# A change to a kernel

A Trainium2 kernel in raw Bass. Each change is traced through the code before it is run; then its result is given, and at the end why.

## The inputs

From the reference program:

~~~python
D_MODEL = 1024
BATCH = 1
SEQ = 512
DEPTH = 1
CHUNK = 64
N_META = 16
Q_BLOCK = 128
D_MIX = D_MODEL
FOX_HEADS = 8
FOX_HEAD_DIM = 64
FOX_WIDTH = FOX_HEADS * FOX_HEAD_DIM
HG_HEADS = 4
HG_EXPAND = 128
HG_HEAD_V = (D_MIX - FOX_WIDTH) // HG_HEADS
HG_K = HG_HEADS * HG_EXPAND
HG_V = HG_HEADS * HG_HEAD_V
D_FF = -(-8 * D_MODEL // (3 * 256)) * 256
EPS = 1e-6
MASK_VALUE = -1e30
LOG_F_MIN = -30.0
IN_SIZES = (FOX_WIDTH, FOX_WIDTH, FOX_WIDTH, FOX_HEADS, HG_K, HG_K, HG_V, HG_V)
IN_COLS = sum(IN_SIZES)
DEPTH_2 = 2
CONV_WIDTH = 3
D_CONV = D_MODEL
N_RET_HEADS = 4
RET_QK_DIM = 256
RET_V_DIM = 512
D_RET_QK = N_RET_HEADS * RET_QK_DIM
D_RET_V = N_RET_HEADS * RET_V_DIM
ROPE_BASE = 10000.0
RMS_EPS = 1e-6
GN_EPS = 1e-5
D_IN = 4 * D_CONV + 2 * D_RET_QK + 2 * D_RET_V + 2 * D_MODEL
_drawn_inputs = setup_inputs
def setup_inputs(seed=0):
    out = dict(first_inputs(seed))
    for name, value in second_inputs(seed + 1).items():
        if name != "x":
            out[name + "_2"] = value
    return out
def setup_inputs(seed=0):
    import zlib
    import numpy as np
    out = dict(_drawn_inputs(seed))
    spreads = {}
    factors = {'hgrn_norm_w': 2.788, 'conv_b_2': 3.374}
    for name, (base, spread) in spreads.items():
        noise = np.random.default_rng([zlib.crc32(name.encode()), seed]).standard_normal(out[name].shape)
        drawn = base * np.exp(spread * noise) if base else spread * noise
        out[name] = __import__('jax').numpy.asarray(drawn.astype(out[name].dtype))
    for name, factor in factors.items():
        out[name] = (out[name] * factor).astype(out[name].dtype)
    return out
~~~

## The kernel

This version passes the check below. Parts that the changes do not touch are left out, as marked.

~~~python
from contextlib import ExitStack
import concourse.bass as bass
from concourse import mybir
F32 = mybir.dt.float32
F32R = mybir.dt.float32r
BF16 = mybir.dt.bfloat16
I32 = mybir.dt.int32
ALU = mybir.AluOpType
ACT = mybir.ActivationFunctionType
AX = mybir.AxisListType
P = 128
D = 1024
KT = D // P
META = 16
SEQ = 512
L = META + SEQ
XT = SEQ // P
FF = 2816
FT = FF // P
HEADS = 4
EPS = 1e-6
GN_EPS = 1e-5
F_MIN = 9.357622968840175e-14
LEVELS = 7
Q_IN, Q_OUT, Q_FF, Q_DOWN, Q_B2 = 0, 7, 9, 20, 26
Q_HEAD, Q_CONV, Q_MERGE, Q_WO, Q_LAYER = 4, 16, 24, 30, 32
QUADS = Q_B2 + 2 * Q_LAYER
A_OUT, A_FF, A_DOWN, A_B2 = 14, 18, 40, 44
A_HEAD, A_CONV, A_MERGE, A_WO, A_LAYER = 10, 40, 56, 68, 72
V_MIX, V_FFN, V_FINAL, V_HNORM, V_LB, V_PRE, V_POST = 0, 8, 16, 24, 25, 29, 45
V_CW, V_CB, V_GN, V_BIAS = 61, 109, 125, 157
V_EPS = V_BIAS + 2 * 4 * Q_LAYER
V_COLS = V_EPS + 2
KEYS = [(0, META)] + [(META + P * i, META + P * (i + 1)) for i in range(XT)]
def build(nc, io):
    with ExitStack() as ctx:
        def sb(name, shape, dt=F32, scope=ctx):
            return scope.enter_context(nc.sbuf_tensor(name, shape, dt))
        def sem(name):
            return ctx.enter_context(nc.semaphore(name))
# ... lines 41 to 49 left out
        sq = sb("sq", [P, 2, L])
        ssum = sb("ssum", [P, L])
        rstd = sb("rstd", [P, L])
        meta2 = sb("meta2", [P, KT, META])
        ea = sb("ea", [P, 2, L])
        mix = ExitStack()
        proj = sb("proj", [P, 28, L], F32, mix)
# ... lines 57 to 65 left out
        gl, sgq, vt = (sb("hg_" + n, [P, L], F32, hg) for n in ("g", "sgq", "vt"))
        vn = sb("hg_vn", [P, 5, P], F32, hg)
# ... lines 68 to 74 left out
        act_carrier = sb("hg_act_carrier", [P, 1], F32, hg)
# ... lines 76 to 112 left out
        rh = sb("rh", [P, 4, L], F32R, ret)
# ... lines 114 to 116 left out
        om = sb("om", [P, 4, META], F32, ret)
        rl = sb("rl", [P, 4, L], F32R, ret)
# ... lines 119 to 128 left out
        ps = ctx.enter_context(nc.psum_tensor("ps", [P, 8, 512], F32))
        raw_full = [sem(f"raw_full{i}") for i in range(4)]
        hi_ready, lo_ready = sem("hi_ready"), sem("lo_ready")
        panel_done = sem("panel_done")
        half_done = sem("half_done")
        acc_free = [sem(f"acc_free{i}") for i in range(2)]
# ... lines 135 to 145 left out
        wff_hi, wff_lo, ff_psum, ff_abs, ff_ln, cum_ready = (sem(n) for n in (
            "wff_hi", "wff_lo", "ff_psum", "ff_abs", "ff_ln", "cum_ready"))
# ... lines 148 to 151 left out
        hg_sig, hg_f, hg_g, hg_vt, hg_vpsum, hg_vn, hg_exp_in, hg_exp_out = (sem("hg_" + n) for n in (
            "sig", "f_ready", "g_ready", "vt_ready", "v_psum", "v_nat", "exp_in", "exp_out"))
# ... lines 154 to 158 left out
        hg_kl, hg_gate = sem("hg_k_ready"), sem("hg_gate_ready")
# ... lines 160 to 163 left out
        osq_ready = sem("osq_ready")
# ... lines 165 to 168 left out
        def full(t):
            return t.rearrange("p (a b) -> p a b", a=2)
        def seq(t):
            return t[:, META:L].rearrange("p (a b) -> p a b", a=2)
        def acc(slot, n=L):
            return ps[:, 2 * slot:2 * slot + 2, 0:n // 2]
        def col(c, width=1):
            return vec[:, bass.ds(c, width)]
        def tile(t, i):
            return t[:, bass.ds(i, 1), :].rearrange("p a b -> p (a b)")
        def scores(b):
            return ps[:, 2 * b:2 * b + 2, :].rearrange("p a b -> p (a b)")[:, 240:240 + L]
        def bias(quad, s):
            return col(4 * quad + (s + V_BIAS - 4 * Q_B2))
# ... lines 183 to 201 left out
        def _(pool):
# ... lines 203 to 221 left out
            def split_low(q, s):
                pool.wait_ge(hi_ready, 4 * q + (s + 1))
                nc.gpsimd.tensor_tensor(wl[:, s % 2, :], raw[:, s, :], wh[:, s % 2, :].bitcast(F32),
                                        ALU.subtract).then_inc(lo_ready, 1)
# ... lines 226 to 230 left out
            for dst, src in zip(staged_sel, (io["sel"][:, 0:4 * P], io["sel"][:, 4 * P:8 * P])):
                pool.dma_start(dst, src).then_inc(fox_loaded, 16)
            pool.dma_start(sq[:, 1, 0:P], io["causal"]).then_inc(fox_loaded, 16)
            with pool.Fori(0, HEADS) as hd:
                for s in range(4):
                    for l in (2 * s, 2 * s + 1):
                        pool.wait_ge(hg_exp_out, (LEVELS + 1) * hd + (l + 1))
                        if l >= 2:
                            pool.wait_ge(hg_s, LEVELS * hd + (l - 1))
                        nc.gpsimd.tensor_tensor(kl[:, l % 2, :], sgq[:, META:L], ek[:, l % 2, :],
                                                ALU.mult).then_inc(hg_kl, 1)
                    split_low(hd + 3 + (s + 2) // 4, (s + 2) % 4)
            for s in (2, 3):
# ... lines 244 to 248 left out
            for dst, name in ((cos, "cos"), (sin, "sin"), (decx, "decx"), (decm, "decm")):
                pool.dma_start(dst[:], io[name]).then_inc(tables_loaded, 16)
            pool.memset(mean_g[:], 1.0 / (4 * P)).then_inc(consts_set, 1)
            with pool.Fori(0, 2) as lay:
# ... lines 253 to 255 left out
                for k in range(4):
                    pool.wait_ge(post_ready, 4 * lay + (k + 1))
                    nc.gpsimd.tensor_tensor(h[:, 2 * k + 1, :], h[:, 2 * k + 1, :], y[:, 2 * k + 1, :],
                                            ALU.add).then_inc(h_odd, 1)
        @block.scalar
        def _(act):
            def split_ahead(quad, s):
                s2 = (s + 2) % 4
                act.wait_ge(raw_full[s2], 16 * quad + 16 * (1 + (s + 2) // 4))
                act.wait_ge(panel_done, 4 * quad + (s + 1))
                nc.scalar.activation(wh[:, s2 % 2, :], raw[:, s2, :], ACT.Copy).then_inc(hi_ready, 1)
            def split_value(index, slot, dst, vindex=None, c0=0):
                act.wait_ge(val_ready, (index if vindex is None else vindex) + 1)
                nc.scalar.activation(dst, val[:, slot, c0:L], ACT.Copy).then_inc(valhi_ready, 1)
            def squares(first, tile0=None):
                for k in range(KT):
                    if tile0 is not None:
                        act.wait_ge((h_even, h_odd)[k % 2], tile0 + (k // 2 + 1))
                    elif k % 2 == 0:
                        act.wait_ge(h_loaded[k // 2], 32 if k == 0 else 16)
                    act.wait_ge(sq_free, first + (k + 1))
                    nc.scalar.activation(sq[:, k % 2, :], h[:, k, :], ACT.Square).then_inc(sq_ready, 1)
            eps, gn_eps = col(V_EPS), col(V_EPS + 1)
            def take_root(nth, eps, c0=0):
                act.wait_ge(meansq_ready, nth + 1)
                view = seq if c0 else full
                nc.scalar.activation(view(rstd[:]), acc(2, L - c0), ACT.Sqrt, bias=eps).then_inc(root_ready, 1)
            squares(0)
            act.wait_ge(small_loaded, 16 * 5)
            nc.scalar.activation(wffh[:], wff_raw, ACT.Copy).then_inc(wff_hi, 1)
            take_root(0, eps)
            for s in range(2):
                act.wait_ge(raw_full[s], 16)
                nc.scalar.activation(wh[:, s, :], raw[:, s, :], ACT.Copy).then_inc(hi_ready, 1)
            for k in range(KT):
                split_value(k, k % 2, uh[:, k, :])
# ... lines 292 to 299 left out
            act.drain()
            nc.scalar.activation(ct, ct, ACT.Ln, bias=1.0).then_inc(ff_ln, 1)
            def evacuate(s, dst):
                nc.scalar.activation(full(dst), acc(s % 2), ACT.Copy).then_inc(acc_free[s % 2], 1)
            with act.Fori(0, 3) as q:
                for s in range(4):
                    split_ahead(q, s)
                    evacuate(s, tile(proj, 4 * q + (12 + s)))
            def head_sigmoids(hd):
                nc.scalar.activation(gl[:], tile(proj, hd + 16), ACT.Sigmoid, scale=-1.0)
                nc.scalar.activation(sgq[:], tile(proj, hd + 12), ACT.Sigmoid).then_inc(hg_sig, 1)
            act.drain()
            head_sigmoids(0)
            with act.Fori(0, HEADS) as hd:
                act.wait_ge(hg_f, hd + 1)
                nc.scalar.activation(gl[:], gl[:], ACT.Ln).then_inc(hg_g, 1)
                act.wait_ge(hg_min, hd + 1)
                nc.scalar.activation(em[:], em[:], ACT.Exp).then_inc(hg_mout, 1)
                for s, first in enumerate((24, 0, 4, 8)):
                    for l in (2 * s, 2 * s + 1):
                        act.wait_ge(hg_exp_in, (LEVELS + 1) * hd + (l + 1))
                        nc.scalar.activation(eq[:, l % 2, :], eq[:, l % 2, :], ACT.Exp)
                        nc.scalar.activation(ek[:, l % 2, :], ek[:, l % 2, :], ACT.Exp).then_inc(hg_exp_out, 1)
                    split_ahead(hd + 3, s)
                    evacuate(s, tile(proj, hd + first))
                act.wait_ge(hg_kl, (LEVELS + 1) * hd + (LEVELS + 1))
                nc.scalar.activation(act_carrier[:], eps, ACT.Copy)
                nc.scalar.activation(ea[:, 0, :], tile(proj, hd + 24), ACT.Sigmoid).then_inc(hg_gate, 1)
                head_sigmoids(hd + 1)
                act.wait_ge(hg_o, hd + 1)
                nc.scalar.activation(sq[:, 0, 0:SEQ], ps[:, 6, :], ACT.Square).then_inc(hg_sq, 1)
                act.wait_ge(hg_ss, hd + 1)
                nc.scalar.activation(rstd[:, 0:SEQ], ps[:, 7, :], ACT.Sqrt, bias=eps).then_inc(hg_root, 1)
            act.wait_ge(val_ready, 8 + HEADS)
            for k in range(HEADS):
                nc.scalar.activation(uh[:, 4 + k, META:L], proj[:, 24 + k, META:L], ACT.Copy)                    .then_inc(valhi_ready, 1)
            with act.Fori(0, 4) as hp:
                for n in range(8):
                    b, i = n % 2, n % 4
                    nk = KEYS[i + 1][1]
                    act.wait_ge(negmax_ready, 8 * hp + (n + 1))
                    act.wait_ge(probsT_psum, 8 * hp + (n + 1))
                    act.wait_ge(heads_ready, 8 * hp + (n + 1))
                    nc.scalar.activation(probs[:, b, 0:nk], scores(b)[:, 0:nk], ACT.Exp,
# ... lines 344 to 353 left out
            with act.Fori(0, 11) as r:
                for s in range(4):
                    split_ahead(r + Q_FF, s)
                    if s % 2 == 0:
                        nc.scalar.activation(seq(ea[:, s // 2, :]), acc(0, SEQ), ACT.Sigmoid).then_inc(sig_ready, 1)
                    else:
                        j = s // 2
# ... lines 361 to 365 left out
            with act.Fori(0, 2) as lay:
# ... lines 367 to 372 left out
                with act.Fori(0, HEADS) as hd:
                    quad = 4 * hd + quad0
                    it = 4 * lay + hd
                    for s in range(4):
                        split_ahead(quad, s)
                        act.wait_ge(ret_used, 8 * it + (s + 1))
                        nc.scalar.activation(full(kq[:, s, :]), acc(s % 2), ACT.Identity,
                                             bias=bias(quad, s)).then_inc(acc_free[s % 2], 1)
                    for s in range(4):
                        split_ahead(quad + 1, s)
                        if s >= 2:
                            act.wait_ge(vt_psum, 4 * it + (s - 1))
                        nc.scalar.activation(full(vraw[:, s % 2, :]), acc(s % 2), ACT.Identity,
                                             bias=bias(quad + 1, s)).then_inc(acc_free[s % 2], 1)
                    for s in range(4):
                        split_ahead(quad + 2, s)
                        nc.scalar.activation(full(zg[s]), acc(s % 2), ACT.Sigmoid,
                                             bias=bias(quad + 2, s)).then_inc(sig_ready, 1)
                        if s == 1:
                            act.wait_ge(v_centred, it + 1)
                            nc.scalar.activation(rvh[0:META, 0, :], rvn[0:META, 0, :], ACT.Copy)
                            nc.scalar.activation(rvh[:, 1:4, :], rvn[:, 1:4, :], ACT.Copy).then_inc(vh_ready, 1)
                            for t, (ka, kb) in enumerate(KEYS[:4]):
                                act.wait_ge(sd_ready, 5 * it + (t + 1))
                                part = (slice(0, kb - ka), t, slice(ka, L))
                                nc.scalar.activation(sdh[part], sd[part], ACT.Copy).then_inc(sh_ready, 1)
                    for s in range(4):
                        split_value(i0 + 4 * hd + (8 + s), s % 2, rh[:, s, :], v0 + 4 * hd + (8 + s))
                        nc.scalar.activation(sq[:, s % 2, 0:META], om[:, s, :], ACT.Square)
                        nc.scalar.activation(sq[:, s % 2, META:L], ps[:, 4 + s, :], ACT.Square).then_inc(osq_ready, 1)
                    for s in range(4):
                        act.wait_ge(half_done, 4 * it + (s + 1))
                        act.wait_ge(ret_used, 8 * it + (2 * s + 1))
                        nc.scalar.activation(full(kq[:, 2 * s % 4, :]), acc(0), ACT.Copy).then_inc(acc_free[0], 1)
                        act.drain().then_inc(ret_ready, 1)
                        split_ahead(quad + 3, s)
                        act.wait_ge(ret_used, 8 * it + (2 * s + 2))
                        nc.scalar.activation(full(kq[:, 2 * s % 4 + 1, :]), acc(1), ACT.Copy).then_inc(acc_free[1], 1)
                        act.drain().then_inc(ret_ready, 1)
                        if s == 0:
                            take_root(6 * lay + hd + 4, gn_eps)
                with act.Fori(0, KT) as j:
                    quad = quad0 + Q_CONV + j
                    for s in range(4):
                        split_ahead(quad, s)
# ... lines 418 to 424 left out
                with act.Fori(0, 2) as r:
                    quad = quad0 + Q_MERGE + 3 * r
                    for n in range(12):
# ... lines 428 to 432 left out
                        if m == 0:
                            nc.scalar.activation(full(dst), acc(n % 2), ACT.Copy).then_inc(acc_free[n % 2], 1)
                        else:
                            nc.scalar.activation(full(dst), acc(n % 2), ACT.Sigmoid,
                                                 bias=bias(quad + n // 4, n % 4)).then_inc(acc_free[n % 2], 1)
                for k in range(KT):
                    act.wait_ge(y_ready, 8 * lay + (k + 3))
                    nc.scalar.activation(uh[:, k, :], y[:, k, :], ACT.Copy).then_inc(valhi_ready, 1)
                with act.Fori(0, 2) as r:
                    for s in range(4):
                        split_ahead(quad0 + Q_WO + r, s)
                        if s == 0:
                            act.wait_ge(vallo_ready, i0 + 40)
                        nc.scalar.activation(full(tile(y, 4 * r + s)), acc(s % 2), ACT.Copy)\
                            .then_inc(acc_free[s % 2], 1)
                take_root(6 * lay + 8, eps)
        @block.vector
        def _(dve):
            v = nc.vector
            def low_part(index, slot, dst, hi, c0=0):
                dve.wait_ge(valhi_ready, index + 1)
                v.tensor_tensor(dst, val[:, slot, c0:L], hi.bitcast(F32), ALU.subtract).then_inc(vallo_ready, 1)
                dve.drain()
            def inv_rms(nth, c0=0):
                dve.wait_ge(root_ready, nth + 2)
                v.reciprocal(rstd[:, c0:L], rstd[:, c0:L])
                dve.drain()
            def add_square(t, c0=0):
                t = t[:, c0:L]
                v.tensor_tensor(sq[:, 0, c0:L], t, t, ALU.mult)
                dve.drain()
                v.tensor_tensor(ssum[:, c0:L], ssum[:, c0:L], sq[:, 0, c0:L], ALU.add)
            def apply_norm(index, nth, src, wcol, c0):
                inv_rms(nth, c0)
                for k in range(KT + 1):
                    if k < KT:
                        v.scalar_tensor_tensor(val[:, k % 2, c0:L], src[:, k, c0:L], wcol(k), rstd[:, c0:L],
                                               ALU.mult, ALU.mult).then_inc(val_ready, 1)
                    if k >= 1:
                        low_part(index + (k - 1), (k - 1) % 2, ul[:, k - 1, c0:L], uh[:, k - 1, c0:L], c0)
# ... lines 473 to 476 left out
            apply_norm(0, 0, h, lambda k: col(V_MIX + k), 0)
            dve.wait_ge(ff_ln, 1)
            v.scalar_tensor_tensor(cz, cz, 0.0, ct, ALU.min, ALU.subtract)
            dve.wait_ge(consts_set, 2)
# ... lines 481 to 502 left out
            def head_start(hd):
                qh, kin = tile(proj, hd + 12), tile(proj, hd + 16)
                dve.wait_ge(hg_sig, hd + 1)
                v.tensor_scalar(kin, gl[:], lb1[:, bass.ds(hd, 1)], None, ALU.mult)
                dve.drain()
                v.tensor_scalar(gl[:], kin, -1.0, 1.0, ALU.mult, ALU.add)
                dve.drain()
                v.tensor_scalar(gl[:], gl[:], F_MIN, None, ALU.max).then_inc(hg_f, 1)
                v.tensor_copy(vt[:], tile(proj, hd + 20)).then_inc(hg_vt, 1)
                v.scalar_tensor_tensor(qh, qh, float(P) ** -0.5, sgq[:], ALU.mult, ALU.mult)
                dve.drain()
                v.tensor_copy(sgq[:], kin)
            head_start(0)
            with dve.Fori(0, HEADS) as hd:
                lev = (LEVELS + 1) * hd
                qh, kin = tile(proj, hd + 12), tile(proj, hd + 16)
                v.memset(amat[:], 0.0)
                dve.wait_ge(hg_vpsum, hd + 1)
                v.tensor_copy(vn[:, 1:5, :], ps[:, 4, :].rearrange("p (a b) -> p a b", a=4))
                v.tensor_copy(vn[0:META, 0, :], ps[0:META, 5, 0:P]).then_inc(hg_vn, 1)
                dve.wait_ge(hg_g, hd + 1)
                v.tensor_tensor_scan(pm[:], ones[:, 0:META], gl[:, 0:META], 0.0, ALU.mult, ALU.add)
                dve.drain()
                v.tensor_tensor(em[:], pm[:, META - 1:META].broadcast_to([P, META]), pm[:],
                                ALU.subtract).then_inc(hg_min, 1)
                def exponents(l):
                    b = l % 2
                    if l == 0:
                        v.tensor_tensor(eq[:, b, :], gl[:, META:L], odd[:], ALU.mult)
                        dve.drain()
                        v.tensor_scalar(ek[:, b, :], eq[:, b, :], -1.0, None, ALU.mult).then_inc(hg_exp_in, 1)
                        return
                    v.tensor_tensor_scan(eq[:, b, :], resets[:, l - 1, :], gl[:, META:L], 0.0, ALU.mult, ALU.add)
                    dve.drain()
                    w = 2 ** l
                    e3 = eq[:, b, :].rearrange("p (n b) -> p n b", b=w)
                    v.tensor_tensor(ek[:, b, :].rearrange("p (n b) -> p n b", b=w),
                                    e3[:, :, w - 1:w].broadcast_to([P, SEQ // w, w]), e3,
                                    ALU.subtract).then_inc(hg_exp_in, 1)
                exponents(0)
                dve.wait_ge(hg_mout, hd + 1)
                v.tensor_tensor(km[:], kin[:, 0:META], em[:], ALU.mult).then_inc(hg_km, 1)
                for l in range(LEVELS + 2):
                    b = l % 2
                    if l <= LEVELS:
                        if l < LEVELS:
                            if l >= 1:
                                dve.drain()
                                dve.wait_ge(hg_kl, lev + l)
                            exponents(l + 1)
                        dve.wait_ge(hg_exp_out, lev + (l + 1))
                        if l >= 2:
                            dve.wait_ge(hg_s, LEVELS * hd + (l - 1))
                        v.tensor_tensor(ql[:, b, :], qh[:, META:L], eq[:, b, :], ALU.mult).then_inc(hg_q, 1)
                    if 1 <= l <= LEVELS:
                        m = l - 1
                        dve.drain()
                        dve.wait_ge(hg_s, LEVELS * hd + l)
                        v.memset(carrier[:, m:m + 1], 0.0)
                        v.copy_predicated(amat.rearrange("p (a b) -> p a b", a=XT),
# ... lines 563 to 575 left out
                dve.drain()
                dve.wait_ge(hg_gate, hd + 1)
                v.tensor_tensor(ea[:, 0, :], tile(proj, hd + 24), ea[:, 0, :], ALU.mult)
                head_start(hd + 1)
# ... lines 580 to 583 left out
                dve.drain()
                v.tensor_tensor(tile(proj, hd + 24)[:, META:L], ot, ea[:, 0, META:L], ALU.mult).then_inc(val_ready, 1)
                dve.drain().then_inc(hg_inv, 1)
            dve.wait_ge(fox_loaded, 48)
# ... lines 588 to 596 left out
            dve.drain()
            def fox_step(hp, n, first=False):
                if n == 0:
                    v.tensor_copy(qs[:], tile(proj, hp))
# ... lines 601 to 652 left out
            with dve.Fori(0, 11) as r:
                for s in range(4):
                    j = s // 2
                    if s % 2 == 0:
                        dve.wait_ge(sig_ready, 2 * r + (j + 1))
                        v.tensor_tensor(seq(gs[:]), acc(0, SEQ), seq(ea[:, j, :]), ALU.mult).then_inc(acc_free[0], 1)
                        dve.drain()
                    else:
                        dve.wait_ge(panel_done, 4 * r + (4 * Q_FF + s + 1))
                        v.tensor_tensor(seq(val[:, j, :]), acc(1, SEQ), seq(gs[:]), ALU.mult).then_inc(acc_free[1], 1)
                        dve.drain().then_inc(val_ready, 1)
                        low_part(2 * r + (24 + j), j, tile(gl_, 2 * r + j), tile(gh, 2 * r + j), META)
            v.memset(ssum[:], 0.0)
            with dve.Fori(0, 2) as r:
                for t in range(4):
                    dve.wait_ge(panel_done, 12 * r + (4 * Q_DOWN + 3 * t + 3))
                    x = seq(tile(h, 4 * r + t))
                    v.tensor_tensor(x, acc(t % 2, SEQ), x, ALU.add).then_inc(acc_free[t % 2], 1)
                    dve.drain()
                    add_square(tile(h, 4 * r + t), c0=META)
# ... lines 673 to 678 left out
            with dve.Fori(0, 2) as lay:
# ... lines 680 to 684 left out
                with dve.Fori(0, HEADS) as hd:
# ... lines 686 to 688 left out
                    for n, dst in enumerate((kr, qr)):
                        dve.wait_ge(acc_free[0], a0 + (n + 2))
                        dve.wait_ge(acc_free[1], a0 + (n + 2))
                        x1, x2 = kq[:, 2 * n, :], kq[:, 2 * n + 1, :]
                        v.tensor_tensor(r1[:], x1, cos[:], ALU.mult)
# ... lines 694 to 699 left out
                        dve.drain()
                        v.tensor_tensor(dst[:, 1, :], r1[:], r2[:], ALU.add).then_inc(rope_ready, 1)
                        dve.drain()
                    def silu(s):
                        dve.wait_ge(sig_ready, 24 * lay + 4 * hd + (22 + s + 1))
                        v.scalar_tensor_tensor(full(zg[s]), acc(s % 2), bias(quad + 2, s), full(zg[s]),
                                               ALU.add, ALU.mult).then_inc(acc_free[s % 2], 1)
                    for j in range(4):
                        dve.wait_ge(vt_psum, 4 * it + (j + 1))
                        v.tensor_copy(rvn[:, 1:5, P * j:P * j + P], ps[:, 4, :].rearrange("p (a b) -> p a b", a=4))
                        v.tensor_copy(rvn[0:META, 0, P * j:P * j + P], ps[0:META, 5, 0:P]).then_inc(vn_ready, 1)
# ... lines 711 to 722 left out
                    silu(1)
                    dve.wait_ge(s_psum, 5 * it + 1)
                    dm = decm[:, bass.ds(hd, 1), :].rearrange("p a b -> p (a b)")
                    v.tensor_tensor(sd[0:META, 0, META:L], ps[0:META, 6, :], dm[:, META:L], ALU.mult)
                    v.tensor_tensor(sd[0:META, 0, 0:META], ps[0:META, 7, 0:META], dm[:, 0:META],
                                    ALU.mult).then_inc(sd_ready, 1)
                    for i in range(XT):
                        w = SEQ - P * i
                        dx = decx[:, bass.ds(hd, 1), :].rearrange("p a b -> p (a b)")
                        dve.wait_ge(s_psum, 5 * it + (i + 2))
                        v.tensor_tensor(sd[:, i + 1, META + P * i:L], ps[:, 4 + i % 2, 0:w], dx[:, 0:w],
                                        ALU.mult).then_inc(sd_ready, 1)
                    dve.drain()
                    dve.wait_ge(vh_ready, it + 1)
                    v.tensor_tensor(rvl[0:META, 0, :], rvn[0:META, 0, :], rvh[0:META, 0, :].bitcast(F32), ALU.subtract)
                    v.tensor_tensor(rvl[:, 1:4, :], rvn[:, 1:4, :], rvh[:, 1:4, :].bitcast(F32), ALU.subtract)
                    for t, (ka, kb) in enumerate(KEYS[:4]):
                        dve.wait_ge(sh_ready, 4 * it + (t + 1))
                        part = (slice(0, kb - ka), t, slice(ka, L))
                        v.tensor_tensor(sdl[part], sd[part], sdh[part].bitcast(F32), ALU.subtract)
                    dve.drain().then_inc(parts_ready, 1)
                    silu(2)
                    silu(3)
                    dve.wait_ge(o_psum_m, it + 1)
                    v.tensor_copy(om[:], ps[:, 7, 0:4 * META].rearrange("p (a b) -> p a b", a=4))\
                        .then_inc(om_ready, 1)
                    dve.drain()
                    for j in range(4):
                        gain = col(16 * lay + 4 * hd + (V_GN + j))
                        v.scalar_tensor_tensor(val[:, j % 2, 0:META], om[:, j, :], gain, zg[j][:, 0:META],
                                               ALU.mult, ALU.mult)
                        dve.wait_ge(o_psum, 4 * it + (j + 1))
                        out = ps[:, 4 + j, :]
                        v.scalar_tensor_tensor(val[:, j % 2, META:L], out, gain, zg[j][:, META:L],
                                               ALU.mult, ALU.mult).then_inc(val_ready, 1)
                        low_part(i0 + 4 * hd + (8 + j), j % 2, rl[:, j, :], rh[:, j, :])
                        if j:
                            dve.wait_ge(osq_ready, 4 * it + (j + 1))
                            v.tensor_tensor(ssum[:], sq[:, 0, :] if j == 1 else ssum[:], sq[:, j % 2, :], ALU.add)
                            dve.drain()
                    dve.drain().then_inc(ssum_ready, 1)
                    inv_rms(6 * lay + hd + 4)
                    for s in range(8):
                        dve.wait_ge(ret_ready, 8 * it + (s + 1))
                        v.tensor_tensor(kq[:, s % 4, :], kq[:, s % 4, :], rstd[:], ALU.mult)
                        dve.drain()
                        v.tensor_tensor(y[:, s, :], y[:, s, :], kq[:, s % 4, :], ALU.add).then_inc(ret_used, 1)
                with dve.Fori(0, KT) as j:
                    quad = quad0 + Q_CONV + j
                    a0 = A_LAYER * lay + 2 * j + (A_B2 + A_CONV)
                    dve.wait_ge(acc_free[0], a0 + 2)
                    dve.wait_ge(panel_done, 4 * quad + 2)
                    v.memset(cu[:, 0:2], 0.0)
                    v.scalar_tensor_tensor(full(cu[:, 2:L + 2]), acc(1), bias(quad, 1), full(eh[:]),
                                           ALU.add, ALU.mult).then_inc(acc_free[1], 1)
                    dve.drain()
                    cw = 24 * lay + j + V_CW
# ... lines 780 to 784 left out
                    dve.drain()
                    dve.wait_ge(panel_done, 4 * quad + 3)
                    v.scalar_tensor_tensor(full(cb_[:]), acc(0), bias(quad, 2), full(c2[:]),
                                           ALU.add, ALU.mult).then_inc(acc_free[0], 1)
                    dve.wait_ge(sig_ready, 24 * lay + j + (22 + 16 + 1))
                    v.scalar_tensor_tensor(full(cs[:]), acc(1), bias(quad, 3), full(ea[:, 1, :]),
                                           ALU.add, ALU.mult).then_inc(acc_free[1], 1)
                    dve.drain()
                    v.tensor_tensor(val[:, 0, :], cs[:], cb_[:], ALU.mult).then_inc(val_ready, 1)
                    low_part(i0 + 24 + j, 0, tile(cl, j), tile(ch, j))
                with dve.Fori(0, 2) as r:
                    a0 = A_LAYER * lay + 6 * r + (A_B2 + A_MERGE)
                    for t in range(4):
                        for n in range(3 * t + 1, 3 * t + 3):
                            dve.wait_ge(acc_free[n % 2], a0 + (n // 2 + 2))
                        yt = tile(y, 4 * r + t)
                        v.tensor_tensor(m1[:], ya[:, t % 2, :], g1[:, t % 2, :], ALU.mult)
                        v.tensor_tensor(m2[:], yt, g2[:, t % 2, :], ALU.mult)
                        dve.drain()
                        v.tensor_tensor(yt, m1[:], m2[:], ALU.add).then_inc(y_ready, 1)
                        dve.drain()
                for k in range(KT):
                    dve.wait_ge(valhi_ready, i0 + (33 + k))
                    v.tensor_tensor(ul[:, k, :], y[:, k, :], uh[:, k, :].bitcast(F32), ALU.subtract)\
                        .then_inc(vallo_ready, 1)
# ... lines 810 to 819 left out
                for k in range(KT + 1):
# ... lines 821 to 824 left out
                    if k % 2:
                        dve.drain()
                        v.tensor_tensor(h[:, k - 1, :], h[:, k - 1, :], y[:, k - 1, :], ALU.add).then_inc(h_even, 1)
                dve.drain()
        @block.tensor
        def _(pe):
# ... lines 831 to 840 left out
            pe.sem_inc(ret_used, 4)
            def product(slot, wslot, xh, xl, k0, k1, rows0, first, last, n, ready=None):
                half = n // 2
                c = L - n
                for k in range(k0, k1):
                    if ready is not None and k - k0 < ready[1]:
                        pe.wait_ge(vallo_ready, ready[0] + (k - k0 + 1))
                    wcol = slice(P * k, P * k + P)
                    for w, x, part in ((wh, xh, 0), (wh, xl, 1), (wl, xh, 2)):
                        for a in range(2):
                            out = mm(ps[:, 2 * slot + a, 0:half], w[:, wslot, wcol],
                                     x(rows0 + k - k0, c + a * half, c + (a + 1) * half),
                                     start=first and k == k0 and part == 0,
                                     stop=last and k == k1 - 1 and part == 2)
                return out
            def xu(t, off=0):
                return lambda k, a, b: t[:, k, a - off:b - off]
            def use_panel(quad, s, a, xh=xu(uh), xl=xu(ul), n=L, ready=None):
                pe.wait_ge(lo_ready, 4 * quad + (s + 1))
                pe.wait_ge(acc_free[s % 2], a + 1)
                product(s % 2, s % 2, xh, xl, 0, KT, 0, True, True, n, ready).then_inc(panel_done, 1)
            def sum_squares(first, nth):
                pe.wait_ge(root_ready, nth + 1)
                half = L // 2
                for k in range(KT):
                    pe.wait_ge(sq_ready, first + (k + 1))
                    for a in range(2):
                        out = mm(ps[:, 4 + a, 0:half], mean_d[:], sq[:, k % 2, a * half:(a + 1) * half],
                                 start=k == 0, stop=k == KT - 1)
                    out.then_inc(sq_free, 1)
                pe.drain().then_inc(meansq_ready, 1)
            def mean_square(sums, nth, weight, n=L):
                pe.wait_ge(root_ready, nth + 1)
                pe.wait_ge(ssum_ready, sums + 1)
                half, c = n // 2, L - n
                for a in range(2):
                    out = mm(ps[:, 4 + a, 0:half], weight[:], ssum[:, c + a * half:c + (a + 1) * half],
                             start=True, stop=True)
                out.then_inc(meansq_ready, 1)
            def transposes(src, done, blocks=KEYS):
                for n, (a, b) in enumerate(blocks):
                    dst = ps[0:b - a, 5, 0:P] if b - a == META else ps[:, 4, P * (n - 1):P * n]
                    out = nc.tensor.transpose(dst, src[:, a:b], ident[:])
                out.then_inc(done, 1)
            pe.wait_ge(consts_set, 1)
            sum_squares(0, 0)
            pe.wait_ge(consts_set, 2)
            pe.wait_ge(small_loaded, 16 * 5)
            pe.wait_ge(wff_lo, 1)
            pe.wait_ge(root_ready, 2)
            for k in range(KT):
                pe.wait_ge(vallo_ready, k + 1)
                for w, x, part in ((wffh, uh, 0), (wffh, ul, 1), (wffl, uh, 2)):
                    for a in range(2):
                        out = mm(ps[0:8, 4 + a, 0:L // 2], w[:, 8 * k:8 * k + 8], x[:, k, a * (L // 2):(a + 1) * (L // 2)],
                                 start=k == 0 and part == 0, stop=k == KT - 1 and part == 2)
            out.then_inc(ff_psum, 1)
            with pe.Fori(0, 3) as q:
                for s in range(4):
                    use_panel(q, s, 2 * q + s // 2)
            with pe.Fori(0, HEADS) as hd:
                last = LEVELS % 2
                def level_scores(l):
                    b = l % 2
                    pe.wait_ge(hg_kl, (LEVELS + 1) * hd + (l + 1))
                    pe.wait_ge(hg_q, (LEVELS + 1) * hd + (l + 1))
                    if l >= 2:
                        pe.wait_ge(hg_pred, LEVELS * hd + (l - 1))
                    for i in range(XT):
                        out = mm(ps[:, 6 + b, P * i:P * i + P], kl[:, b, P * i:P * i + P],
                                 ql[:, b, P * i:P * i + P], start=True, stop=True)
                    out.then_inc(hg_s, 1)
                for s in range(3):
                    use_panel(hd + 3, s, 2 * hd + (6 + s // 2))
                    if s == 0:
                        pe.wait_ge(hg_vt, hd + 1)
                        pe.wait_ge(ff_ln, 1)
                        transposes(vt[:], hg_vpsum)
                        pe.wait_ge(hg_inv, hd + 1)
                    level_scores(2 * s)
                    level_scores(2 * s + 1)
                level_scores(LEVELS - 1)
                pe.wait_ge(hg_kl, (LEVELS + 1) * hd + (LEVELS + 1))
                pe.wait_ge(hg_km, hd + 1)
                pe.wait_ge(hg_vn, hd + 1)
                nc.tensor.transpose(ps[0:META, 5, 0:P], km[:], ident[:])
                for i in range(XT - 1):
                    out = nc.tensor.transpose(ps[:, 4, P * i:P * i + P], kl[:, last, P * i:P * i + P], ident[:])
                out.then_inc(hg_kpsum, 1)
                pe.wait_ge(lo_ready, 4 * hd + 16)
                pe.wait_ge(acc_free[1], 2 * hd + 8)
                product(1, 1, xu(uh), xu(ul), 0, 3, 0, True, False, L)
                pe.wait_ge(hg_kn, hd + 1)
# ... lines 934 to 936 left out
                out.then_inc(hg_upsum, 1)
                product(1, 1, xu(uh), xu(ul), 3, KT, 3, False, True, L).then_inc(panel_done, 1)
                pe.wait_ge(hg_pred, LEVELS * hd + LEVELS)
                pe.wait_ge(hg_state, hd + 1)
                pe.wait_ge(hg_q, (LEVELS + 1) * hd + (LEVELS + 1))
                for i in range(XT):
                    dst = ps[:, 6, P * i:P * i + P]
# ... lines 944 to 946 left out
                pe.wait_ge(hg_sq, hd + 1)
                mm(ps[:, 7, :], mean_h[:], sq[:, 0, 0:SEQ], start=True, stop=True).then_inc(hg_ss, 1)
            pe.wait_ge(acc_free[1], A_OUT + 1)
            for j in range(4):
# ... lines 951 to 955 left out
            pe.wait_ge(acc_free[0], A_OUT + 1)
            def fox_step(hp, n, first=False):
                if n < 8:
                    b, i, e = n % 2, n % 4, n // 4
# ... lines 960 to 1013 left out
            with pe.Fori(0, 2) as r:
                for n in range(12):
# ... lines 1016 to 1019 left out
                    product(t % 2, n % 2, xu(gh, META), xu(gl_, META), 0, KT if third < 2 else FT - 2 * KT,
                            KT * third, third == 0, third == 2, SEQ,
                            (24 + KT * third, KT) if t == 0 else None).then_inc(panel_done, 1)
            mean_square(1, 2, mean_d, SEQ)
            pe.wait_ge(consts_set, 3)
            with pe.Fori(0, 2) as lay:
# ... lines 1026 to 1028 left out
                with pe.Fori(0, HEADS) as hd:
# ... lines 1030 to 1034 left out
                    def v_transposes(j):
                        pe.wait_ge(acc_free[j % 2], a0 + (2 + j // 2 + 2))
                        if j:
                            pe.wait_ge(vn_ready, 4 * it + j)
                        else:
                            pe.wait_ge(root_ready, 6 * lay + hd + 5)
                        transposes(vraw[:, j % 2, :], vt_psum)
# ... lines 1042 to 1047 left out
                    use_panel(quad + 2, 1, a0 + 4)
                    pe.wait_ge(rope_ready, 2 * it + 2)
                    for j, (ka, kb) in enumerate(KEYS):
                        if j == 1:
                            pe.wait_ge(vn_ready, 4 * it + 4)
                        if j >= 3:
                            pe.wait_ge(sd_ready, 5 * it + (j - 1))
                        bank = 6 if j == 0 else 4 + (j - 1) % 2
                        qa = META if j == 0 else ka
# ... lines 1057 to 1065 left out
                    use_panel(quad + 2, 3, a0 + 5)
                    pe.wait_ge(parts_ready, it + 1)
                    def parts(t, rows, j, qa, qb):
                        w = slice(P * j, P * j + P)
                        return ((rvh[0:rows, t, w], sdh[0:rows, t, qa:qb]), (rvh[0:rows, t, w], sdl[0:rows, t, qa:qb]),
                                (rvl[0:rows, t, w], sdh[0:rows, t, qa:qb]))
                    for j in range(4):
                        for n, (a, b) in enumerate(parts(0, META, j, 0, META)):
                            out = mm(ps[:, 7, META * j:META * (j + 1)], a, b, start=n == 0, stop=n == 2)
                    out.then_inc(o_psum_m, 1)
                    for j in range(4):
                        if j == 3:
                            pe.wait_ge(om_ready, it + 1)
                        for t, (ka, kb) in enumerate(KEYS[:4]):
                            qa = max(ka, META)
                            for n, (a, b) in enumerate(parts(t, kb - ka, j, qa, L)):
                                mm(ps[:, 4 + j, qa - META:SEQ], a, b, start=t == 0 and n == 0, stop=False)
                        ka = KEYS[4][0]
                        mm(ps[:, 4 + j, ka - META:SEQ], rvn[:, 4, P * j:P * j + P], sd[:, 4, ka:L],
                           start=False, stop=True).then_inc(o_psum, 1)
                    for s in range(4):
                        pe.wait_ge(lo_ready, 4 * quad + (12 + s + 1))
                        pe.wait_ge(acc_free[0], a0 + (6 + s + 1))
                        product(0, s % 2, xu(rh), xu(rl), 0, 4, 0, True, True, L,
                                (i0 + 4 * hd + 8, 4) if s == 0 else None).then_inc(half_done, 1)
                        pe.wait_ge(acc_free[1], a0 + (6 + s + 1))
                        product(1, s % 2, xu(rh), xu(rl), 4, 8, 0, True, True, L).then_inc(panel_done, 1)
                        if s == 0:
                            mean_square(5 * lay + hd + 2, 6 * lay + hd + 4, mean_g)
                with pe.Fori(0, KT) as j:
                    for s in range(4):
                        use_panel(quad0 + Q_CONV + j, s, A_LAYER * lay + 2 * j + (A_B2 + A_CONV + s // 2))
                with pe.Fori(0, 2) as r:
                    for n in range(12):
                        a = A_LAYER * lay + 6 * r + (A_B2 + A_MERGE + n // 2)
                        x = (xu(ch), xu(cl)) if n % 3 == 0 else (xu(uh), xu(ul))
                        use_panel(quad0 + Q_MERGE + 3 * r + n // 4, n % 4, a, *x,
                                  ready=(i0 + 24, KT) if n == 0 else None)
                with pe.Fori(0, 2) as r:
                    for s in range(4):
                        use_panel(quad0 + Q_WO + r, s, A_LAYER * lay + 2 * r + (A_B2 + A_WO + s // 2),
                                  ready=(i0 + 32, KT) if s == 0 else None)
                mean_square(5 * lay + 6, 6 * lay + 8, mean_d)
def panels(w):
    import numpy as np
    k, n = w.shape
    out = np.zeros((n // P, P, KT, P), np.float32)
    out[:, :, :k // P] = w.reshape(k // P, P, n // P, P).transpose(2, 1, 0, 3)
    return out
# ... lines 1115 to 1129 left out
        for hd in range(HEADS):
# ... lines 1131 to 1142 left out
    def put(c, x):
        x = np.asarray(x).reshape(-1, P)
        v[:, c:c + len(x)] = x.T
# ... lines 1146 to 1158 left out
        for hd in range(HEADS):
# ... lines 1160 to 1187 left out
def kernel(**inputs):
# ... lines 1189 to 1192 left out
    def feature_major(a):
        return np.ascontiguousarray(a.reshape(-1, KT, P).transpose(2, 1, 0))
# ... lines 1195 to 1203 left out
    io = {n: nc.dram_tensor("in_" + n, a.shape, mybir.dt.from_np(a.dtype), kind="ExternalInput").ap()
          for n, a in arrays.items()}
    io["out"] = nc.dram_tensor("out", (P, KT, SEQ), F32, kind="ExternalOutput").ap()
# ... lines 1207 to 1210 left out
~~~

## The check

Each version is built for the chip and then run in the instruction-level simulator with its race detector on. The run must end, and the outputs must be finite and agree with the reference within bounds. A version can fail by a data race, a semaphore race, a deadlock, NaN or inf, wrong values, a read of memory that it has not written, or a refusal by the build. The simulator fills memory that was never written with NaN and refuses most reads of bytes that still belong to an earlier tile. The race detector takes semaphore waits and drains, with what follows from them, as order. Queue order serves between TensorE's matmuls and transposes, except in the row-tile case below; on another engine it does not order a compute instruction's write after an earlier compute instruction's read, whatever the distance. It also counts as data races, when nothing orders them, two engines on one PSUM bank and 32-partition quadrant, reads included; two matmuls from different row tiles of one tiling mode into one bank and quadrant; and two Pool instructions in which different Q7 cores both read or both write the same 16 partitions, the cores being counted from each operand's start partition. A wait on an engine's compute instruction covers its earlier compute instructions. Most reads of SBUF or PSUM bytes last written under another tensor's name are refused, padding included.

## Change 1, to the kernel above

~~~diff
--- before.py
+++ after.py
@@ -320,12 +320,13 @@
                         act.wait_ge(hg_exp_in, (LEVELS + 1) * hd + (l + 1))
                         nc.scalar.activation(eq[:, l % 2, :], eq[:, l % 2, :], ACT.Exp)
                         nc.scalar.activation(ek[:, l % 2, :], ek[:, l % 2, :], ACT.Exp).then_inc(hg_exp_out, 1)
+                    if s == 3:
+                        act.wait_ge(hg_kl, (LEVELS + 1) * hd + (LEVELS + 1))
+                        nc.scalar.activation(act_carrier[:], eps, ACT.Copy)
+                        nc.scalar.activation(ea[:, 0, :], tile(proj, hd + 24), ACT.Sigmoid).then_inc(hg_gate, 1)
+                        head_sigmoids(hd + 1)
                     split_ahead(hd + 3, s)
                     evacuate(s, tile(proj, hd + first))
-                act.wait_ge(hg_kl, (LEVELS + 1) * hd + (LEVELS + 1))
-                nc.scalar.activation(act_carrier[:], eps, ACT.Copy)
-                nc.scalar.activation(ea[:, 0, :], tile(proj, hd + 24), ACT.Sigmoid).then_inc(hg_gate, 1)
-                head_sigmoids(hd + 1)
                 act.wait_ge(hg_o, hd + 1)
                 nc.scalar.activation(sq[:, 0, 0:SEQ], ps[:, 6, :], ACT.Square).then_inc(hg_sq, 1)
                 act.wait_ge(hg_ss, hd + 1)
@@ -517,9 +518,6 @@
                 lev = (LEVELS + 1) * hd
                 qh, kin = tile(proj, hd + 12), tile(proj, hd + 16)
                 v.memset(amat[:], 0.0)
-                dve.wait_ge(hg_vpsum, hd + 1)
-                v.tensor_copy(vn[:, 1:5, :], ps[:, 4, :].rearrange("p (a b) -> p a b", a=4))
-                v.tensor_copy(vn[0:META, 0, :], ps[0:META, 5, 0:P]).then_inc(hg_vn, 1)
                 dve.wait_ge(hg_g, hd + 1)
                 v.tensor_tensor_scan(pm[:], ones[:, 0:META], gl[:, 0:META], 0.0, ALU.mult, ALU.add)
                 dve.drain()
@@ -542,6 +540,9 @@
                 exponents(0)
                 dve.wait_ge(hg_mout, hd + 1)
                 v.tensor_tensor(km[:], kin[:, 0:META], em[:], ALU.mult).then_inc(hg_km, 1)
+                dve.wait_ge(hg_vpsum, hd + 1)
+                v.tensor_copy(vn[:, 1:5, :], ps[:, 4, :].rearrange("p (a b) -> p a b", a=4))
+                v.tensor_copy(vn[0:META, 0, :], ps[0:META, 5, 0:P]).then_inc(hg_vn, 1)
                 for l in range(LEVELS + 2):
                     b = l % 2
                     if l <= LEVELS:
@@ -746,6 +747,9 @@
                     dve.wait_ge(o_psum_m, it + 1)
                     v.tensor_copy(om[:], ps[:, 7, 0:4 * META].rearrange("p (a b) -> p a b", a=4))\
                         .then_inc(om_ready, 1)
+                    def add_tile(j):
+                        dve.wait_ge(osq_ready, 4 * it + (j + 1))
+                        v.tensor_tensor(ssum[:], sq[:, 0, :] if j == 1 else ssum[:], sq[:, j % 2, :], ALU.add)
                     dve.drain()
                     for j in range(4):
                         gain = col(16 * lay + 4 * hd + (V_GN + j))
@@ -755,11 +759,10 @@
                         out = ps[:, 4 + j, :]
                         v.scalar_tensor_tensor(val[:, j % 2, META:L], out, gain, zg[j][:, META:L],
                                                ALU.mult, ALU.mult).then_inc(val_ready, 1)
+                        if j >= 2:
+                            add_tile(j - 1)
                         low_part(i0 + 4 * hd + (8 + j), j % 2, rl[:, j, :], rh[:, j, :])
-                        if j:
-                            dve.wait_ge(osq_ready, 4 * it + (j + 1))
-                            v.tensor_tensor(ssum[:], sq[:, 0, :] if j == 1 else ssum[:], sq[:, j % 2, :], ALU.add)
-                            dve.drain()
+                    add_tile(3)
                     dve.drain().then_inc(ssum_ready, 1)
                     inv_rms(6 * lay + hd + 4)
                     for s in range(8):
@@ -898,8 +901,10 @@
             with pe.Fori(0, 3) as q:
                 for s in range(4):
                     use_panel(q, s, 2 * q + s // 2)
+            pe.wait_ge(ff_ln, 1)
             with pe.Fori(0, HEADS) as hd:
                 last = LEVELS % 2
+                pe.wait_ge(hg_vt, hd + 1)
                 def level_scores(l):
                     b = l % 2
                     pe.wait_ge(hg_kl, (LEVELS + 1) * hd + (l + 1))
@@ -910,12 +915,10 @@
                         out = mm(ps[:, 6 + b, P * i:P * i + P], kl[:, b, P * i:P * i + P],
                                  ql[:, b, P * i:P * i + P], start=True, stop=True)
                     out.then_inc(hg_s, 1)
+                transposes(vt[:], hg_vpsum)
                 for s in range(3):
                     use_panel(hd + 3, s, 2 * hd + (6 + s // 2))
                     if s == 0:
-                        pe.wait_ge(hg_vt, hd + 1)
-                        pe.wait_ge(ff_ln, 1)
-                        transposes(vt[:], hg_vpsum)
                         pe.wait_ge(hg_inv, hd + 1)
                     level_scores(2 * s)
                     level_scores(2 * s + 1)
@@ -1086,10 +1089,17 @@
                     for s in range(4):
                         pe.wait_ge(lo_ready, 4 * quad + (12 + s + 1))
                         pe.wait_ge(acc_free[0], a0 + (6 + s + 1))
-                        product(0, s % 2, xu(rh), xu(rl), 0, 4, 0, True, True, L,
-                                (i0 + 4 * hd + 8, 4) if s == 0 else None).then_inc(half_done, 1)
-                        pe.wait_ge(acc_free[1], a0 + (6 + s + 1))
-                        product(1, s % 2, xu(rh), xu(rl), 4, 8, 0, True, True, L).then_inc(panel_done, 1)
+                        if s == 0:
+                            product(0, 0, xu(rh), xu(rl), 0, 3, 0, True, False, L, (i0 + 4 * hd + 8, 3))
+                            pe.wait_ge(acc_free[1], a0 + 7)
+                            product(1, 0, xu(rh), xu(rl), 4, 7, 0, True, False, L)
+                            product(0, 0, xu(rh), xu(rl), 3, 4, 3, False, True, L,
+                                    (i0 + 4 * hd + 11, 1)).then_inc(half_done, 1)
+                            product(1, 0, xu(rh), xu(rl), 7, 8, 3, False, True, L).then_inc(panel_done, 1)
+                        else:
+                            product(0, s % 2, xu(rh), xu(rl), 0, 4, 0, True, True, L).then_inc(half_done, 1)
+                            pe.wait_ge(acc_free[1], a0 + (6 + s + 1))
+                            product(1, s % 2, xu(rh), xu(rl), 4, 8, 0, True, True, L).then_inc(panel_done, 1)
                         if s == 0:
                             mean_square(5 * lay + hd + 2, 6 * lay + hd + 4, mean_g)
                 with pe.Fori(0, KT) as j:
~~~

### Trace

1. Hunks in order.
 - ACT head loop: the `hg_kl` wait, `act_carrier`, the gate sigmoid into `ea[:, 0, :]` and `head_sigmoids(hd + 1)` (`gl`, `sgq`) move ahead of `split_ahead(hd + 3, 3)` and `evacuate(3, ...)`.
 - DVE head loop: the `hg_vpsum` wait and the two `vn` copies from banks 4 and 5 move behind the `km` product.
 - DVE retention: the adds into `ssum` from `sq` become `add_tile`, delayed by one tile; their `osq_ready` waits move too, and one drain goes.
 - PE head loop: the `ff_ln` wait leaves the loop, and the `hg_vt` wait and `transposes(vt)` move ahead of panel 0.
 - PE retention, s=0: the two products on slots 0 and 1 are cut into 3+1 row tiles and interleaved; `half_done`, `panel_done` and `acc_free[1]` are involved.

2. ACT, deadlock. Can `hg_kl >= 8*hd + 8` be met before `split_ahead(hd+3, 3)`? Pool's l=7 step needs `hg_exp_out` 8hd+8, which ACT has just issued, and `hg_s` 7hd+6, which is PE level 5. Before l=6 and l=7 Pool runs `split_low(hd+4, 0)`, needing `hi_ready` 4hd+17. The two opening splits plus `split_ahead` up to (hd+3, 2) give 2+4(hd+3)+3 = 4hd+17. PE's panel s=2 needs `acc_free[0]` 2hd+8, given by evacuation s=0. The fourth panel's product lies behind `hg_kl` on PE and is not needed by it. No cycle appears.

3. ACT, overwritten data. The last DVE read of `gl` in the level loop is in `exponents(7)`, and ACT waited for `hg_exp_in` 8hd+8. Pool's last read of `sgq` is the l=7 product, which the `hg_kl` wait covers. The gate reads `proj` tile hd+24, evacuated at s=0; Pool's l=7 product waited for an `hg_exp_out` later than that evacuation, so the chain returns to ACT through `hg_kl`. For `ea[:, 0, :]`, the previous head's last DVE read precedes `hg_min` hd+1 in DVE order, which ACT waited for. Evacuation 3 writes `proj` hd+8, at most tile 11, which the moved sigmoids do not touch.

4. `vn` copies. The work now ahead of the `hg_vpsum` wait includes writes of `km`, `pm`, `em`, `eq` and `ek`. Could PE of the previous head still read `km`? DVE has waited for `hg_g` hd+1; ACT issued that `Ln` after its own wait for `hg_ss` hd, a PE matmul behind the `km` transpose. That transitive chain closes it. The Pool read of `ek[:, 0]` at l=6 is covered by the `hg_s` wait for level 6, since that level waited for `hg_kl` 8hd+7. The `vn` write still follows `hg_vpsum`, hence PE's old reads.

5. PE transposes. On head 0 banks 4 and 5 held the forget product. `hg_vt` 1 comes from `head_start(0)`, behind DVE's forget work and `hg_sig` 1, and `ff_ln` is waited for outside the loop. On a middle head, 2, PE reaches the transposes after `hg_state` 2 and `hg_ss` of head 1. The state lines and the definition of `ot` are left out; the printed waits `hg_kn` and `hg_state` stand before this point. `hg_vpsum` hd+1 needs only `hg_vt` hd+1, already given by DVE, so no hang.

6. DVE retention, trips by hand, taking it=0. Does each `sq` slot survive until its delayed add?
 - ACT per s: `split_value(...)` waits for `val_ready` of tile s and copies into `rh`; then `nc.scalar.activation(sq[:, s % 2, 0:META], om[:, s, :], ACT.Square)` and the second Square with `osq_ready`.
 - j=0: product into `val[:, 0]`, `val_ready`, low part. ACT s=0 writes `sq[:, 0]`, `osq_ready` 1.
 - j=1: product, `val_ready`, low part. ACT s=1 writes `sq[:, 1]`, `osq_ready` 2. No add takes place here now.
 - j=2: the product carries `.then_inc(val_ready, 1)`; only after it does DVE run `add_tile(1)`, which waits for `osq_ready` 2 and reads `sq[:, 0, :]` and `sq[:, 1, :]`.

7. At j=2 ACT is released by that same `val_ready`. Its s=2 turn copies `val[:, 0]` to `rh[:, 2]`, then writes `sq[:, 0, 0:META]` and `sq[:, 0, META:L]`. Is anything between `add_tile(1)` and that write a wait by ACT on DVE? The loop has only the `val_ready` wait, met by the instruction before the add. `low_part` for j=2 is DVE waiting for ACT through `valhi_ready`, the wrong direction. The `osq_ready` 2 wait orders the add after ACT s=1, not before ACT s=2. In the old code the add for j=1 and a drain stood ahead of the j=2 product, so `val_ready` of tile 2 covered the reads.

8. `v0` is set in lines left out. Could the ACT wait be for a later count? A wait for tile 3's increment would need DVE's j=3 product, which lies behind `low_part` j=2, which waits for ACT's tile-2 copy; that would hang the passing version. So the wait is satisfied by tile 2 at the latest, and the read of `sq[:, 0, :]` and its overwrite are unordered. The Trainium architecture page states that engines run in parallel and synchronise only through semaphores, so queue position on one gives nothing to the other.

9. The other adds. At j=3 `add_tile(2)` reads `ssum` and `sq[:, 0, :]`; the drain in `low_part` j=2 orders `ssum`, and ACT s=3 writes only `sq[:, 1]`. That s=3 write follows `val_ready` of tile 3, behind the drain that closed `add_tile(1)`. `add_tile(3)` has the `low_part` j=3 drain before it and a drain after it. Only the first add is exposed.

10. PE retention s=0. Slot 0 takes k 0..2, waiting for `vallo_ready` i0+4hd+9 to +11; slot 1 takes k 4..6 with rows 0..2; then k=3 waits for (i0+4hd+11)+1 with row 3, and k=7 uses row 3. The open groups are in banks 0,1 and 2,3, so no start flag clears another group's bits. `acc_free[1]` a0+7 equals the old count at s=0. ACT waits for `half_done` before reading slot 0, and DVE's low parts do not depend on slot 1. No fault here.

11. Forecast: the moves in the head loop hold on the printed lines. The retention change lets ACT's third Square overwrite `sq[:, 0]` while DVE's delayed first add reads it, with no ordering on any schedule. The detector should report this at the first retention head, before any output is compared; finite wrong values would be only a consequence.

Verdict before the run: it fails with a data race (chance of passing: 3 in 100).

### Result

The version failed with a data race.

~~~text
RaceCondition: Single-core race (core 0)
WRITE(sq) without proper synchronization with prior op READ(sq) which is DVE instruction #724, but this WRITE is only synchronized with DVE instructions through #723.
Prior Instruction I-2943 : DVE TensorTensor wait:S[osq_ready]>=R[DVE_tmp_2755] out=[dt.float32@ssum_set:[[528, 128], [1, 528]]] in=[dt.float32@sq_set:[[1056, 128], [1, 528]], dt.float32@sq_set+528:[[1056, 128], [1, 528]]] op=AluOpType.add 
Current Instruction I-1205 : ACT Activation out=[dt.float32@sq_set:[[1056, 128], [1, 16]]] in=[dt.float32@om_set+32:[[64, 128], [1, 16]], 0, 1, 0] func=ActivationFunctionType.Square 
~~~

## Trying a fix

Step 7 found this fault. The READ(sq), DVE #724, is the add in `add_tile(1)`; the ACT Square reading `om_set+32` is the turn s=2, writing `sq[:, 0, 0:META]`, synchronized only through #723. The add must precede the increment of `val_ready` for tile 2.

~~~diff
--- before.py
+++ after.py
@@ -757,9 +757,9 @@
                                                ALU.mult, ALU.mult)
                         dve.wait_ge(o_psum, 4 * it + (j + 1))
+                        if j >= 2:
+                            add_tile(j - 1)
                         out = ps[:, 4 + j, :]
                         v.scalar_tensor_tensor(val[:, j % 2, META:L], out, gain, zg[j][:, META:L],
                                                ALU.mult, ALU.mult).then_inc(val_ready, 1)
-                        if j >= 2:
-                            add_tile(j - 1)
                         low_part(i0 + 4 * hd + (8 + j), j % 2, rl[:, j, :], rh[:, j, :])
                     add_tile(3)
~~~

The wait on `val_ready` now covers the add as an earlier DVE instruction, so the third Square follows its reads. `osq_ready` counts 2 and 3 come from ACT turns released by earlier tiles, so no cycle arises. The drain in `low_part` for j=2 still separates the first two adds on `ssum`, and the j=3 drain serves the last. The interleaved PE products may hide a second fault, but their starts, rows and counts agree. Chance of passing: 92 in 100.

The patched version passed the check.

The run confirms that the add, placed before the product that raises `val_ready`, ends the race; the patched version was not run on a chip. The patch cures the fault. It gives up most of the delay: `add_tile(j - 1)` now trails only the META product and the `o_psum` wait. At j=3 that order is not needed, since ACT's s=3 turn writes `sq[:, 1]`. No other place needs mending, and no run tested a hunk alone.

## Why change 1 failed

The deciding rule is that one engine's work is ordered against another's only through semaphores, and a wait on an engine's compute instruction covers that instruction and its earlier compute instructions, not one issued after it. The Trainium architecture page calls unsynchronised concurrent access a real hazard. In the passing kernel the add and a `dve.drain()` preceded the j=2 product. A chip is exposed too: the add could pick up tile 2's squares in place of tile 0's. Whether the timing would hit is not run.

The trace in hindsight. The forecast before the first run was right, and steps 6 and 7, which decide it, hold. Step 8 rests partly on `v0`, whose definition is left out; its deadlock argument closes the gap, and the message agrees. Step 5 leans on left-out state lines, and step 2 on the unprinted starting value of `acc_free`. The patched version passed with the head-loop moves and the split products of step 10 unchanged, which settles those doubts for this check. The message does not say which retention head it met first.

To carry over. When a read of a buffer slot is delayed past an instruction that increments a semaphore, check whether that increment is the one which releases the other engine to overwrite the slot; a wait by the reader on the writer's earlier turn does not protect it.
